# A change to a kernel

A Trainium2 kernel in raw Bass. Each change is traced through the code before it is run; then its result is given, and at the end why.

## The inputs

From the reference program:

~~~python
D_MODEL = 1024
BATCH = 1
SEQ = 2048
DEPTH = 1
ATTN_HEADS = 16
ATTN_KV_HEADS = 4
HEAD_DIM = 64
ATTN_WIDTH = ATTN_HEADS * HEAD_DIM
KV_WIDTH = ATTN_KV_HEADS * HEAD_DIM
WINDOW = 128
BLOCK = 128
REL_BUCKETS = 32
REL_MAX_DIST = 128
SSM_EXPAND = 2
SSM_WIDTH = SSM_EXPAND * D_MODEL
SSM_HEAD_DIM = 64
SSM_HEADS = SSM_WIDTH // SSM_HEAD_DIM
SSM_GROUPS = 4
SSM_HEADS_PER_GROUP = SSM_HEADS // SSM_GROUPS
SSM_STATE = 128
CONV_WIDTH = 4
CHUNK = 128
XBC_WIDTH = SSM_WIDTH + 2 * SSM_GROUPS * SSM_STATE
DT_MIN = 0.001
DT_MAX = 0.1
N_BRANCH = 2
IN_WIDTH = ATTN_WIDTH + 2 * KV_WIDTH + ATTN_WIDTH + SSM_WIDTH + XBC_WIDTH + SSM_HEADS + N_BRANCH * D_MODEL
EPS = 1e-6
kernel_name = "hybrid_swa_sink_ssd_gated_merge"
_drawn_inputs = setup_inputs
def setup_inputs(seed: int = 0) -> dict:
    key = jax.random.key(seed)
    ks = jax.random.split(key, 20)
    nrm = jax.random.normal
    L, D = DEPTH, D_MODEL
    dt0 = jnp.exp(jax.random.uniform(ks[12], (L, SSM_HEADS)) * (math.log(DT_MAX) - math.log(DT_MIN)) + math.log(DT_MIN))
    return {
        "x": nrm(ks[0], (BATCH, SEQ, D), jnp.float32),
        "c": nrm(ks[1], (BATCH, D), jnp.float32),
        "w_ada": nrm(ks[2], (L, D, 3 * D)) * (0.5 * D ** -0.5),
        "b_ada": 0.01 * nrm(ks[3], (L, 3 * D)),
        "norm_w": 1 + 0.02 * nrm(ks[4], (L, D)),
        "w_in": nrm(ks[5], (L, D, IN_WIDTH)) * D ** -0.5,
        "q_norm_w": 1 + 0.02 * nrm(ks[6], (L, HEAD_DIM)),
        "k_norm_w": 1 + 0.02 * nrm(ks[7], (L, HEAD_DIM)),
        "rel_bias": 0.5 * nrm(ks[8], (REL_BUCKETS, ATTN_HEADS)),
        "sinks": 0.5 * nrm(ks[9], (L, ATTN_HEADS)),
        "conv_w": nrm(ks[10], (L, CONV_WIDTH, XBC_WIDTH)) * CONV_WIDTH ** -0.5,
        "conv_b": 0.01 * nrm(ks[11], (L, XBC_WIDTH)),
        "dt_bias": dt0 + jnp.log(-jnp.expm1(-dt0)),
        "a_log": jnp.log(jax.random.uniform(ks[13], (L, SSM_HEADS), minval=1.0, maxval=16.0)),
        "d_skip": 1 + 0.1 * nrm(ks[14], (L, SSM_HEADS)),
        "ssm_norm_w": 1 + 0.02 * nrm(ks[15], (L, SSM_WIDTH)),
        "w_attn_proj": nrm(ks[16], (L, ATTN_WIDTH, D)) * ATTN_WIDTH ** -0.5,
        "w_ssm_proj": nrm(ks[17], (L, SSM_WIDTH, D)) * SSM_WIDTH ** -0.5,
        "w_out": nrm(ks[18], (L, D, D)) * D ** -0.5,
    }
def setup_inputs(seed=0):
    import zlib
    import numpy as np
    out = dict(_drawn_inputs(seed))
    spreads = {}
    factors = {'b_ada': 8.0,
     'norm_w': 8.0,
     'q_norm_w': 8.0,
     'k_norm_w': 8.0,
     'rel_bias': 7.942,
     'sinks': 200.0,
     'conv_b': 64.0,
     'd_skip': 200.0,
     'ssm_norm_w': 200.0}
    for name, (base, spread) in spreads.items():
        noise = np.random.default_rng([zlib.crc32(name.encode()), seed]).standard_normal(out[name].shape)
        drawn = base * np.exp(spread * noise) if base else spread * noise
        out[name] = __import__('jax').numpy.asarray(drawn.astype(out[name].dtype))
    for name, factor in factors.items():
        out[name] = (out[name] * factor).astype(out[name].dtype)
    return out
~~~

## The kernel

This version passes the check below. Parts that the changes do not touch are left out, as marked.

~~~python
import math
from contextlib import ExitStack
import numpy as np
import concourse.bass as bass
from concourse import mybir
F32, F32R, U32 = mybir.dt.float32, mybir.dt.float32r, mybir.dt.uint32
ALU, ACT, AX = mybir.AluOpType, mybir.ActivationFunctionType, mybir.AxisListType.X
P = 128
D = 1024
S = 2048
KT = D // P
H, KV, HD = 16, 4, 64
GRP = H // KV
SW, SH, SG, SN = 2048, 32, 4, 128
R = SH // SG
CW = 4
NBLK = S // P
# ... lines 18 to 20 left out
MM = 512
# ... lines 22 to 32 left out
NTILES = sum(k[2] for k in KINDS)
# ... lines 34 to 41 left out
def exists(n):
    return not isinstance(n, int) or n >= 0
# ... lines 44 to 50 left out
    return bass.AP(tensor=t.tensor, offset=offset, ap=ap)
def build(nc, a, out):
    scratch = {n: nc.dram_tensor("scr_" + n, (c * P, S), F32, kind="Internal").ap()
               for _, _, c, n in KINDS}
    scratch["attn"] = nc.dram_tensor("scr_attn", (D, S), F32, kind="Internal").ap()
    scratch["y"] = nc.dram_tensor("scr_y", (SW, S), F32, kind="Internal").ap()
    scratch["m"] = nc.dram_tensor("scr_m", (D, S), F32, kind="Internal").ap()
    scratch["rs"] = nc.dram_tensor("scr_rs", (SW // P, S), F32, kind="Internal").ap()
    scratch["rowcum"] = nc.dram_tensor("scr_rowcum", (NBLK * SH, P), F32, kind="Internal").ap()
    scratch["bias"] = nc.dram_tensor("scr_bias", (H, 2 * P), F32, kind="Internal").ap()
    with ExitStack() as ctx:
        def sb(n, s, d=F32):
            return ctx.enter_context(nc.sbuf_tensor(n, s, d))
        k = dict(
            ident=sb("ident", [P, P]), ones=sb("ones", [P, P]), headones=sb("headones", [P, P]),
            triu=sb("triu", [P, P]), tril=sb("tril", [P, P]), neg=sb("neg", [P, P]),
            negcur=sb("negcur", [P, P]),
            bias=sb("bias", [P, H, P]), sink=sb("sink", [P, H]),
# ... lines 69 to 71 left out
            dtb=sb("dtb", [SH, 1]), aneg=sb("aneg", [P, SH]), eps=sb("eps", [P, 1]),
        )
        setup(nc, a, scratch, k)
        with ExitStack() as hctx:
            h = [hctx.enter_context(nc.sbuf_tensor(n, [P, KT, S], F32R)) for n in ("h_hi", "h_lo")]
            normalise(nc, a, k, h)
            project(nc, a, scratch, k, h)
        with ExitStack() as dctx:
            dec = {n: dctx.enter_context(nc.sbuf_tensor("dec_" + n, [P, NBLK * SH], F32))
                   for n in ("dt", "cum", "toend", "chunk")}
            decays(nc, scratch, k, dec)
            mixers(nc, scratch, k, dec)
        merge(nc, a, scratch, k, out)
class Stage:
    def __init__(self, nc, name):
        self.nc, self.name, self.ctx = nc, name, ExitStack()
# ... lines 88 to 91 left out
    def sb(self, n, s, d=F32):
        return self.ctx.enter_context(self.nc.sbuf_tensor(f"{self.name}_{n}", s, d))
    def ps(self, n, s):
        return self.ctx.enter_context(self.nc.psum_tensor(f"{self.name}_psum_{n}", s, F32))
    def sem(self, n):
        return self.ctx.enter_context(self.nc.semaphore(f"{self.name}_{n}"))
    def block(self):
        return self.ctx.enter_context(self.nc.Block())
def setup(nc, a, scratch, k):
    with Stage(nc, "setup") as st:
# ... lines 102 to 110 left out
        small, onesem, wsem = st.sem("small_loaded"), st.sem("bias_in_loaded"), [st.sem("wada0_loaded"), st.sem("wada1_loaded")]
        consts = st.sem("consts_made")
        ctanh, silu, accd, modp, brp, brs, bst, bld, fin, al_e, chd, modd = [st.sem(n) for n in (
            "c_tanh", "c_silu", "ada_accumulated", "mod_product", "bias_rows_product", "bias_rows_copied",
            "bias_rows_stored", "skew_loaded", "columns_made", "a_exponential", "c_halved", "mod_made")]
        flipped, bias_made = st.sem("bias_flipped"), st.sem("bias_made")
# ... lines 117 to 228 left out
            nc.vector.tensor_scalar(k["gate"][:, :], mod[:, 2 * KT:3 * KT], 0.5, None, ALU.mult).then_inc(fin, 1)
# ... lines 230 to 236 left out
        x_loaded = [st.sem("x0_loaded"), st.sem("x1_loaded")]
# ... lines 238 to 249 left out
            def norm(t, b, j):
                act.wait_ge(x_loaded[b], 16 * j + 16)
                if exists(t - 2):
                    act.wait_ge(transposed, t - 1)
                nc.scalar.activation(xn[:, b, :], x[:, b, :], ACT.Square, accum_out=ss[:, b:b + 1]).then_inc(squares, 1)
                act.wait_ge(squares, t + 1)
                nc.scalar.activation(root[:, b:b + 1], ss[:, b:b + 1], ACT.Sqrt, bias=k["eps"][:, :], scale=1.0 / D).then_inc(rooted, 1)
                act.wait_ge(rstd_made, t + 1)
                nc.scalar.activation(xn[:, b, :], x[:, b, :], ACT.Copy, scale=rstd[:, b:b + 1]).then_inc(x_normed, 1)
                act.wait_ge(h_made, t + 1)
                nc.scalar.activation(h_hi[:, :, bass.ds(t * P, P)],
                                     h32[:, b, :].rearrange("p (k t) -> p k t", k=KT), ACT.Copy).then_inc(hi_made, 1)
# ... lines 262 to 269 left out
                    last = nc.tensor.transpose(tp[:, b, kk * P:(kk + 1) * P], xn[:, b, kk * P:(kk + 1) * P], k["ident"][:, :])
# ... lines 271 to 298 left out
        hi_made, lo_made, multiplied, squared, summed, res_begun, tapped, u_made, inverted, res_made, padded = [
            st.sem(n) for n in ("hi_made", "lo_made", "multiplied", "squared", "summed", "res_begun",
                                "tapped", "u_made", "inverted", "res_made", "padded")]
# ... lines 302 to 314 left out
        before = {}
# ... lines 316 to 416 left out
def decays(nc, scratch, k, dec):
    NCH = NBLK * SH
    TERMS = 8
    with Stage(nc, "decay") as st:
# ... lines 421 to 423 left out
        loaded, biased, turned, cumulated, v1, a1, stored, done = [st.sem(n) for n in (
# ... lines 425 to 427 left out
        def _(sp):
            sp.dma_start(dtt[:, :], scratch["dt"][0:SH, :]).then_inc(loaded, 16)
            sp.wait_ge(done, 1)
            sp.dma_start(scratch["rowcum"].rearrange("(m p) l -> p m l", p=P), rows[:, :, :]).then_inc(stored, 16)
            sp.wait_ge(stored, 16)
        @blk.tensor
        def _(pe):
            pe.wait_ge(biased, 1)
            for c in range(NBLK):
                last = nc.tensor.transpose(pt[:, c * SH:(c + 1) * SH], dtt[:, c * P:(c + 1) * P], k["ident"][0:SH, 0:SH])
            last.then_inc(turned, 1)
            pe.wait_ge(cumulated, 1)
            nc.tensor.matmul(pc[:, :], k["triu"][:, :], dta[:, :], start=True, stop=True)
            nc.tensor.matmul(pe_[:, :], k["ones"][:, :], dta[:, :], start=True, stop=True)
            for m in range(4):
                last = nc.tensor.matmul(pr[:, m, :], dta[:, m * P:(m + 1) * P], k["triu"][:, :], start=True, stop=True)
            last.then_inc(turned, 1)
        @blk.scalar
        def _(act):
            act.wait_ge(v1, 2)
            nc.scalar.activation(u[:, :], u[:, :], ACT.Exp, scale=-1.0).then_inc(a1, 1)
            act.wait_ge(turned, 2)
            nc.scalar.activation(dec["chunk"][:, :], pe_[:, :], ACT.Exp).then_inc(a1, 1)
            act.wait_ge(v1, 3 + 4 + TERMS + 3)
            nc.scalar.activation(dec["toend"][:, :], w[:, :], ACT.Exp).then_inc(a1, 1)
            act.wait_ge(a1, 3)
        @blk.vector
        def _(dve):
            dve.wait_ge(loaded, 16)
            nc.vector.tensor_scalar(dtt[:, :], dtt[:, :], k["dtb"][:, :], None, ALU.add).then_inc(biased, 1)
            dve.wait_ge(turned, 1)
            step = [0]
            def chain(ins):
                step[0] += 1
                ins.then_inc(v1, 1)
                dve.wait_ge(v1, step[0])
# ... lines 464 to 473 left out
            chain(nc.vector.scalar_tensor_tensor(w[:, :], w[:, :], 1.0, u[:, :], ALU.add, ALU.mult))
            chain(nc.vector.tensor_scalar(x[:, :], x[:, :], 0.0, None, ALU.max))
            chain(nc.vector.scalar_tensor_tensor(dec["dt"][:, :], w[:, :], 2.0, x[:, :], ALU.mult, ALU.add))
            assert step[0] == 3 + 4 + TERMS + 2
            nc.vector.tensor_tensor(dta[:, :].rearrange("p (c h) -> p c h", h=SH),
                                    dec["dt"][:, :].rearrange("p (c h) -> p c h", h=SH),
                                    k["aneg"][:, None, :].to_broadcast([P, NBLK, SH]), ALU.mult).then_inc(cumulated, 1)
            dve.wait_ge(turned, 2)
            nc.vector.tensor_copy(rows[:, :, :], pr[:, :, :]).then_inc(done, 1)
            nc.vector.tensor_copy(dec["cum"][:, :], pc[:, :]).then_inc(done, 1)
            dve.wait_ge(done, 2)
            dve.wait_ge(a1, 2)
            chain(nc.vector.tensor_tensor(w[:, :], pe_[:, :], dec["cum"][:, :], ALU.subtract))
def mixers(nc, scratch, k, dec):
    assert KV == SG
    G = SG
    XT = R * HD // P
    PAIRS = GRP // 2
    UNITS = 2 * G
    TURNS = NBLK // 2
    with Stage(nc, "mix") as st:
        q = st.sb("q", [P, 2, PAIRS, P]); za = st.sb("za", [P, 2, PAIRS, P]); vt = st.sb("vt", [HD, 2, P])
        bias_cur = st.sb("bias_cur", [P, H, P]); bias_prev = st.sb("bias_prev", [P, H, P])
        keys = [st.sb(f"keys{g}", [P, 2, P]) for g in range(G)]
        vals = [[st.sb(f"vals{g}_{s}", [P, HD]) for s in range(2)] for g in range(G)]
        sc = st.sb("sc", [P, 2, GRP, P]); sp_ = st.sb("sp", [P, GRP, P]); probs = st.sb("probs", [P, GRP, P])
        pcur = st.sb("pcur", [P, GRP, P]); pprev = st.sb("pprev", [P, GRP, P]); carrier = st.sb("carrier", [P, 1])
        mx = st.sb("mx", [P, 2, GRP]); nmx = st.sb("nmx", [P, 2, GRP]); es = st.sb("es", [P, 2, GRP])
# ... lines 502 to 508 stand in the diff
        y = st.sb("y", [P, 2, XT, P]); ysq = st.sb("ysq", [P, XT, P]); ysum = st.sb("ysum", [P, P])
        logs = st.sb("logs", [P, NBLK * G]); rs = st.sb("rs", [P, NBLK * G]); rs_rows = st.sb("rs_rows", [NBLK * G, P])
        p_xt = st.ps("xt", [P, XT, P]); p_cb = st.ps("cb", [P, 4, P]); p_y = st.ps("y", [P, XT, P]); p_st = st.ps("st", [P, R, HD])
        a_loaded = [st.sem(f"attention_in{b}_loaded") for b in range(2)]
        s_loaded = [st.sem(f"scan_in{b}_loaded") for b in range(2)]
        o_stored = [st.sem(f"o{b}_stored") for b in range(2)]
# ... lines 515 to 522 stand in the diff
                "sink_shifted", "exp_made", "sink_exp", "denominated", "inverted", "normalised", "p_turned", "p_copied", "cur_made",
                "prev_made", "weighed", "gated")]
        cb_made, x_turned, b_turned, b_copied, seg_made, masked, xdt_made, xend_made, row_exp, seg_exp, c_scaled, m_made, y_made, \
            states_made, decayed, state_new, skipped, z_gated, squared, halved, y_added, y_summed, logged, rstd_made, rs_turned, rs_copied = [st.sem(n) for n in (
                "cb_made", "x_turned", "b_turned", "b_copied", "seg_made", "masked", "xdt_made", "xend_made", "row_exp", "seg_exp",
                "c_scaled", "m_made", "y_made", "states_made", "decayed", "state_new", "skipped", "z_gated", "squared", "halved",
                "y_added", "y_summed", "logged", "rstd_made", "rs_turned", "rs_copied")]
# ... lines 530 to 537 stand in the diff
            with eng.Fori(1, TURNS - 1) as i:
                for m in range(UNITS):
                    step(i, m, UNITS)
            for m in range(UNITS):
                step(TURNS - 1, m, UNITS - 1 - m)
        def heads(t):
            return t.rearrange("q (half pair) k -> q half pair k", half=2)
        def loads(b, i, m):
            return i * (UNITS // 2) + (m // 2 + 1)
        @blk.sync
        def _(sp):
            def load_first(i, m):
                g, b, s = m % G, m % 2, m // G
                t = bass.ds((i * 2 + s) * P, P)
                src = scratch["rowcum"][bass.ds((i * 2 + s) * SH + g * R, R), :].rearrange("(o h) l -> o h l", o=1)
                sp.dma_start(row[:, b, :, :], src.to_broadcast([P, R, P])).then_inc(s_loaded[b], 16)
                sp.dma_start(bt[:, b, :], scratch["xbc"][SW + g * SN:SW + (g + 1) * SN, t]).then_inc(s_loaded[b], 16)
                sp.dma_start(ct[:, b, :], scratch["xbc"][SW + (SG + g) * SN:SW + (SG + g + 1) * SN, t]).then_inc(s_loaded[b], 16)
                sp.dma_start(q[:, b, :, :], scratch["q"][g * GRP * HD:(g + 1) * GRP * HD, t].rearrange("(c p) t -> p c t", p=P)).then_inc(a_loaded[b], 16)
# ... lines 557 to 567 stand in the diff
                             .rearrange("(c p) t -> p c t", p=P)).then_inc(za_loaded[b], 16)
            def step(i, m, left):
# ... lines 570 to 592 stand in the diff
            for s in range(2):
                for g in range(G):
                    r0 = (s * G + g) * TURNS
                    sp.dma_start(to[s, g], rs_rows[r0:r0 + TURNS, None, :].to_broadcast([TURNS, XT, P])).then_inc(rs_stored, 16)
            sp.wait_ge(rs_stored, 16 * 2 * G)
            for b in range(2):
                sp.wait_ge(o_stored[b], 16 * NBLK * G // 2)
                sp.wait_ge(y_stored[b], 16 * NBLK * G // 2)
        @blk.tensor
# ... lines 602 to 609 stand in the diff
                        pe.wait_ge(prev_biased, n - G)
                    else:
                        pe.wait_ge(cur_biased, n)
                both = exists(n - G)
                for h in range(GRP):
                    half, pair = h % 2, h // 2
                    r = slice(HD * half, HD * half + HD)
                    if both:
                        last = nc.tensor.matmul(score[:, half, pair, :, :], q[r, b, pair, :], keys[g][r, :, :], start=True, stop=True)
# ... lines 619 to 625 stand in the diff
                if exists(n - 1):
                    pe.wait_ge(p_copied, n)
# ... lines 628 to 637 stand in the diff
                if both:
                    pe.wait_ge(prev_made, n + 1 - G)
                for half in range(2):
                    to = p_av[HD * half:HD * half + HD, 0:PAIRS, :]
                    hs = slice(PAIRS * half, PAIRS * half + PAIRS)
                    last = nc.tensor.matmul(to, vals[g][s][:, :], pcur[:, hs, :], start=True, stop=not both)
# ... lines 644 to 698 stand in the diff
        def _(act):
# ... lines 700 to 717 stand in the diff
                    last = nc.scalar.activation(sc[:, b, h, :], sc[:, b, h, :], ACT.Exp, bias=nmx[:, b, h:h + 1], accum_out=den[:, b, h:h + 1])
# ... lines 719 to 739 stand in the diff
            act.wait_ge(logged, 1)
            nc.scalar.activation(rs[:, :], logs[:, :], ACT.Exp, scale=-0.5).then_inc(rstd_made, 1)
            act.wait_ge(rs_turned, 1)
            nc.scalar.activation(rs_rows[:, :], p_cb[0:NBLK * G, 0, :], ACT.Copy).then_inc(rs_copied, 1)
        @blk.gpsimd
        def _(pool):
            def end_inputs(i, m):
                n, g, b, s = i * UNITS + m, m % G, m % 2, m // G
                pool.wait_ge(ready, 1)
                pool.wait_ge(xdt_made, n + 1)
                if exists(n - 2):
                    pool.wait_ge(states_made, n - 1)
# ... lines 752 to 764 stand in the diff
                    pool.wait_ge(weighed, n)
                if m == 0:
                    nc.gpsimd.tensor_tensor(carrier[:, :], k["ones"][:, 0:1], k["ones"][:, 0:1], ALU.add)
                if exists(n - G):
                    nc.gpsimd.affine_select(out=pprev[:, :, :], in_=probs[:, :, :], compare_op=ALU.is_gt, fill=0.0, base=0,
# ... lines 770 to 793 stand in the diff
                    dve.wait_ge(cur_biased, n + 1)
                    dve.wait_ge(prev_biased, n + 1 - G)
                    nc.vector.tensor_tensor(sc[:, b, :, :], sc[:, b, :, :], sp_[:, :, :], ALU.max).then_inc(chosen, 1)
                    dve.wait_ge(chosen, n + 1 - G)
                dve.wait_ge(cur_biased, n + 1)
                nc.vector.tensor_reduce(mx[:, b, :], sc[:, b, :, :], AX, ALU.max).then_inc(maxed, 1)
                dve.wait_ge(maxed, n + 1)
                mxv, nmv, esv = (t[:, b, :].rearrange("q (half pair) -> q half pair", half=2) for t in (mx, nmx, es))
                sink = k["sink"][:, hs].rearrange("q (pair half) -> q half pair", half=2)
                nc.vector.tensor_tensor(mxv, mxv, sink, ALU.max).then_inc(sink_maxed, 1)
# ... lines 804 to 841 stand in the diff
                nc.vector.tensor_tensor(cx[:, b, :, :], cx[:, b, :, :], ct[:, b, None, :].to_broadcast([P, R, P]), ALU.mult).then_inc(c_scaled, 1)
# ... lines 843 to 881 stand in the diff
def merge(nc, a, scratch, k, out):
    HALF = S // 2
    PASSES = [(half, what) for half in range(2) for what in ("attn", "y0", "y1")] + [(0, "out"), (1, "out")]
# ... lines 885 to 889 left out
    with Stage(nc, "merge") as st:
        a_raw = st.sb("a_raw", [P, 2, HALF]); rs_row = st.sb("rs_row", [P, 2, HALF])
        rs_loaded = [st.sem(f"rs{b}_loaded") for b in range(2)]
# ... lines 893 to 901 left out
        w_loaded = [st.sem(f"w{b}_loaded") for b in range(2)]
        a_loaded = [st.sem(f"a{b}_loaded") for b in range(2)]
        side_loaded = [st.sem(f"side{b}_loaded") for b in range(2)]
        prev_loaded = [st.sem(f"prev{b}_loaded") for b in range(2)]
        stored = [st.sem(f"res{b}_stored") for b in range(2)]
        a_normed, w_hi_made, w_lo_made, a_hi_made, a_lo_made, multiplied, gated, out_gated, turned, res_made = [st.sem(n) for n in (
# ... lines 908 to 926 left out
        def _(sp):
            def chunk(c, b, h, p, j):
# ... lines 929 to 998 left out
                        last = nc.tensor.transpose(tok[:, b, t, :], prev[:, b, t * P:(t + 1) * P], k["ident"][:, :])
# ... lines 1000 to 1012 left out
            def step(n, b, h, p, j):
                if not (isinstance(n, int) and n == LAST):
                    if exists(n - 1):
                        act.wait_ge(multiplied, n)
                    high_w(1 - b, h + b)
                if p + 1 < len(PASSES):
                    high_a(n + KT, b, h + KT // 2, p + 1, j)
                if PASSES[p][1] == "out":
                    act.wait_ge(multiplied, n + 1)
                    nc.scalar.activation(prev[:, b, :], acc[:, b, :], ACT.Copy, scale=k["gate"][:, bass.ds(j, 1)]).then_inc(out_gated, 1)
# ... lines 1023 to 1047 left out
            def step(n, b, h, p, j):
                what = PASSES[p][1]
                if not (isinstance(n, int) and n == LAST):
                    low_w(n + 1, 1 - b)
                if p + 1 < len(PASSES):
                    norm_a(n + KT, b, h + KT // 2, p + 1, j)
                    low_a(n + KT, b, h + KT // 2, p + 1, j)
                dve.wait_ge(side_loaded[b], 16 * h + 16)
                if exists(n - 2):
                    dve.wait_ge(stored[b], 16 * h)
                if what == "out":
                    dve.wait_ge(turned, n - (OUT0 - 1))
                    nc.vector.tensor_tensor(res[:, b, :], tok[:, b, :, :].rearrange("p t c -> p (t c)"), side[:, b, :], ALU.add).then_inc(res_made, 1)
                    return
                dve.wait_ge(multiplied, n + 1)
                if what == "attn":
                    nc.vector.tensor_tensor(res[:, b, :], acc[:, b, :], side[:, b, :], ALU.mult).then_inc(res_made, 1)
                    return
                nc.vector.tensor_tensor(res[:, b, :], acc[:, b, :], side[:, b, :], ALU.mult).then_inc(gated, 1)
                seen = NJ * (1 + PASSES[p][0])
                dve.wait_ge(gated, n - (seen - 1))
                dve.wait_ge(prev_loaded[b], 16 * (h - (seen // 2 - 1)))
                nc.vector.tensor_tensor(res[:, b, :], res[:, b, :], prev[:, b, :], ALU.add).then_inc(res_made, 1)
# ... lines 1071 to 1078 left out
def columns(v, copies=1):
# ... lines 1080 to 1110 left out
~~~

## The check

Each version is built for the chip and then run in the instruction-level simulator with its race detector on. The run must end, and the outputs must be finite and agree with the reference within bounds. A version can fail by a data race, a semaphore race, a deadlock, NaN or inf, wrong values, a read of memory that it has not written, or a refusal by the build. The simulator fills memory that was never written with NaN and refuses most reads of bytes that still belong to an earlier tile. The race detector takes semaphore waits and drains, with what follows from them, as order. Queue order serves between TensorE's matmuls and transposes, except in the row-tile case below; on another engine it does not order a compute instruction's write after an earlier compute instruction's read, whatever the distance. It also counts as data races, when nothing orders them, two engines on one PSUM bank and 32-partition quadrant, reads included; two matmuls from different row tiles of one tiling mode into one bank and quadrant; and two Pool instructions in which different Q7 cores both read or both write the same 16 partitions, the cores being counted from each operand's start partition. A wait on an engine's compute instruction covers its earlier compute instructions. Most reads of SBUF or PSUM bytes last written under another tensor's name are refused, padding included.

## Change 1, to the kernel above

~~~diff
--- before.py
+++ after.py
@@ -502,7 +502,7 @@
         den = st.sb("den", [P, 2, GRP]); rden = st.sb("rden", [P, 2, GRP]); o = st.sb("o", [P, 2, PAIRS, P])
         score = st.ps("score", [P, 2, PAIRS, 2, P])
         p_pt = st.ps("pt", [P, GRP, P]); p_av = st.ps("av", [P, 4, P])
-        bt = st.sb("bt", [P, 2, P]); ct = st.sb("ct", [P, 2, P]); xt = st.sb("xt", [P, 2, XT, P]); zt = st.sb("zt", [P, 2, XT, P])
+        bt = st.sb("bt", [P, 2, P]); ct = st.sb("ct", [P, 2, P]); xt = st.sb("xt", [P, 4, XT, P]); zt = st.sb("zt", [P, 2, XT, P])
         row = st.sb("row", [P, 2, R, P]); seg = st.sb("seg", [P, 2, R, P]); cx = st.sb("cx", [P, 2, R, P])
         cbm = st.sb("cbm", [P, 2, P]); btok = st.sb("btok", [P, 2, P]); xdt = st.sb("xdt", [P, 2, R, HD]); xend = st.sb("xend", [P, 2, R, HD])
         state = [st.sb(f"state{g}", [P, R, HD]) for g in range(G)]
@@ -515,8 +515,9 @@
         y_stored = [st.sem(f"y{b}_stored") for b in range(2)]
         za_loaded = [st.sem(f"attention_gate{b}_loaded") for b in range(2)]
         x_loaded = [st.sem(f"scan_values{b}_loaded") for b in range(2)]
+        zm_loaded = [st.sem(f"scan_gate{b}_loaded") for b in range(2)]
         rs_stored = st.sem("rs_stored")
-        A_LOADS, S_LOADS, X_LOADS = 4 * 16, 3 * 16, 2 * 16
+        A_LOADS, S_LOADS = 4 * 16, 3 * 16
         ready, scored, v_turned, v_made, cur_biased, prev_biased, chosen, maxed, sink_maxed, negated, sink_shifted, exp_made, sink_exp, \
             denominated, inverted, normalised, p_turned, p_copied, cur_made, prev_made, weighed, gated = [st.sem(n) for n in (
                 "ready", "scored", "v_turned", "v_made", "cur_biased", "prev_biased", "chosen", "maxed", "sink_maxed", "negated",
@@ -530,8 +531,9 @@
         blk = st.block()
         p_sums = p_cb[:, 2, 0:NBLK * G].rearrange("p (s g i) -> p s g i", s=2, g=G)
         b_psum = p_st[:, 0:P // HD, :].rearrange("p r d -> p (r d)")
+        v_psum = p_st[:, P // HD, :]
         def ahead(i, m, by):
-            return (i, m + by) if m + by < UNITS else (i + 1, m + by - UNITS)
+            return i + (m + by) // UNITS, (m + by) % UNITS
         def steps(eng, step):
             for m in range(UNITS):
                 step(0, m, UNITS)
@@ -557,11 +559,11 @@
                 sp.dma_start(keys[g][0:HD, s, :], scratch["k"][g * HD:(g + 1) * HD, t]).then_inc(a_loaded[b], 16)
                 sp.dma_start(keys[g][HD:P, s, :], scratch["k"][g * HD:(g + 1) * HD, t]).then_inc(a_loaded[b], 16)
                 sp.dma_start(vt[:, b, :], scratch["v"][g * HD:(g + 1) * HD, t]).then_inc(a_loaded[b], 16)
-            def load_values(i, m):
+                sp.dma_start(xt[:, m % 4, :, :], scratch["xbc"][g * R * HD:(g + 1) * R * HD, t].rearrange("(c p) t -> p c t", p=P)).then_inc(x_loaded[b], 16)
+            def load_scan_gate(i, m):
                 g, b, s = m % G, m % 2, m // G
-                t, xr = bass.ds((i * 2 + s) * P, P), slice(g * R * HD, (g + 1) * R * HD)
-                sp.dma_start(xt[:, b, :, :], scratch["xbc"][xr, t].rearrange("(c p) t -> p c t", p=P)).then_inc(x_loaded[b], 16)
-                sp.dma_start(zt[:, b, :, :], scratch["zm"][xr, t].rearrange("(c p) t -> p c t", p=P)).then_inc(x_loaded[b], 16)
+                sp.dma_start(zt[:, b, :, :], scratch["zm"][g * R * HD:(g + 1) * R * HD, bass.ds((i * 2 + s) * P, P)]
+                             .rearrange("(c p) t -> p c t", p=P)).then_inc(zm_loaded[b], 16)
             def load_gate(i, m):
                 g, b, s = m % G, m % 2, m // G
                 sp.dma_start(za[:, b, :, :], scratch["za"][g * GRP * HD:(g + 1) * GRP * HD, bass.ds((i * 2 + s) * P, P)]
@@ -570,23 +572,23 @@
                 n, g, b, s = i * UNITS + m, m % G, m % 2, m // G
                 t = bass.ds((i * 2 + s) * P, P)
                 if left >= 2:
-                    sp.wait_ge(b_turned, n + 1)
-                    sp.wait_ge(seg_made, n + 1)
+                    sp.wait_ge(v_turned, n + 1)
+                    sp.wait_ge(seg_exp, n + 1)
                     sp.wait_ge(c_scaled, n + 1)
                     load_first(*ahead(i, m, 2))
                 sp.wait_ge(ready, 1)
-                sp.wait_ge(z_gated, n + 1)
-                sp.dma_start(scratch["y"][g * R * HD:(g + 1) * R * HD, t].rearrange("(c p) t -> p c t", p=P), y[:, b, :, :]).then_inc(y_stored[b], 16)
-                if left >= 2:
-                    load_values(*ahead(i, m, 2))
                 sp.wait_ge(gated, n + 1)
                 sp.dma_start(scratch["attn"][g * GRP * HD:(g + 1) * GRP * HD, t].rearrange("(c p) t -> p c t", p=P), o[:, b, :, :]).then_inc(o_stored[b], 16)
                 if left >= 2:
                     load_gate(*ahead(i, m, 2))
+                sp.wait_ge(z_gated, n + 1)
+                sp.dma_start(scratch["y"][g * R * HD:(g + 1) * R * HD, t].rearrange("(c p) t -> p c t", p=P), y[:, b, :, :]).then_inc(y_stored[b], 16)
+                if left >= 2:
+                    load_scan_gate(*ahead(i, m, 2))
             for m in range(2):
                 load_first(0, m)
-                load_values(0, m)
                 load_gate(0, m)
+                load_scan_gate(0, m)
             steps(sp, step)
             sp.wait_ge(rs_copied, 1)
             to = scratch["rs"].rearrange("(g c) (i s t) -> s g i c t", c=XT, s=2, t=P)
@@ -602,8 +604,6 @@
         def _(pe):
             def scores(i, m):
                 n, g, b, s = i * UNITS + m, m % G, m % 2, m // G
-                if exists(n - 2):
-                    pe.wait_ge(gated, n - 1)
                 pe.wait_ge(a_loaded[b], A_LOADS * loads(b, i, m))
                 if exists(n - 1):
                     if exists(n - 1 - G):
@@ -619,7 +619,25 @@
                     else:
                         last = nc.tensor.matmul(score[:, half, pair, s, :], q[r, b, pair, :], keys[g][r, s, :], start=True, stop=True)
                 last.then_inc(scored, 1)
-                nc.tensor.transpose(p_av[:, 2, 0:HD], vt[:, b, :], k["ident"][0:HD, 0:HD]).then_inc(v_turned, 1)
+            def prepare(i, m):
+                n, b = i * UNITS + m, m % 2
+                pe.wait_ge(s_loaded[b], S_LOADS * loads(b, i, m))
+                if exists(n - 1):
+                    pe.wait_ge(masked, n)
+                nc.tensor.matmul(p_cb[:, 0, :], bt[:, b, :], ct[:, b, :], start=True, stop=True).then_inc(cb_made, 1)
+                if exists(n - 1):
+                    pe.wait_ge(xdt_made, n)
+                pe.wait_ge(x_loaded[b], 16 * loads(b, i, m))
+                for c in range(XT):
+                    last = nc.tensor.transpose(p_xt[:, c, :], xt[:, m % 4, c, :], k["ident"][:, :])
+                last.then_inc(x_turned, 1)
+                if exists(n - 2):
+                    pe.wait_ge(state_new, n + (G - 1))
+                elif exists(n - 1):
+                    pe.wait_ge(b_copied, n)
+                    pe.wait_ge(v_made, n)
+                nc.tensor.transpose(b_psum, bt[:, b, :], k["ident"][:, :]).then_inc(b_turned, 1)
+                nc.tensor.transpose(v_psum, vt[:, b, :], k["ident"][0:HD, 0:HD]).then_inc(v_turned, 1)
             def turn_p(i, m):
                 n, b = i * UNITS + m, m % 2
                 pe.wait_ge(normalised, n + 1)
@@ -628,10 +646,26 @@
                 for h in range(GRP):
                     last = nc.tensor.transpose(p_pt[:, h, :], sc[:, b, h, :], k["ident"][:, :])
                 last.then_inc(p_turned, 1)
-            def weigh(i, m, more):
+            def outputs(i, m, more):
+                n, g, b = i * UNITS + m, m % G, m % 2
+                pe.wait_ge(xdt_made, n + 1)
+                pe.wait_ge(m_made, n + 1)
+                pe.wait_ge(c_scaled, n + 1)
+                pe.wait_ge(state_new, n + 1)
+                if exists(n - 1):
+                    pe.wait_ge(skipped, n)
+                for r in range(R):
+                    to = p_y[HD * (r % 2):HD * (r % 2) + HD, r // 2, :]
+                    nc.tensor.matmul(to, xdt[:, b, r, :], seg[:, b, r, :], start=True, stop=False)
+                    last = nc.tensor.matmul(to, state[g][:, r, :], cx[:, b, r, :], start=False, stop=True)
+                last.then_inc(y_made, 1)
+                pe.wait_ge(b_copied, n + (2 if more else 1))
+                pe.wait_ge(v_made, n + (2 if more else 1))
+                pe.wait_ge(xend_made, n + 1)
+                nc.tensor.matmul(p_st[:, :, :], btok[:, b, :], xend[:, b, :, :], start=True, stop=True).then_inc(states_made, 1)
+            def weigh(i, m):
                 n, g, s = i * UNITS + m, m % G, m // G
                 both = exists(n - G)
-                pe.wait_ge(v_made, n + (2 if more else 1))
                 if exists(n - 1):
                     pe.wait_ge(gated, n)
                 pe.wait_ge(cur_made, n + 1)
@@ -644,55 +678,26 @@
                     if both:
                         last = nc.tensor.matmul(to, vals[g][1 - s][:, :], pprev[:, hs, :], start=False, stop=True)
                 last.then_inc(weighed, 1)
-            def prepare(i, m):
-                n, b = i * UNITS + m, m % 2
-                pe.wait_ge(s_loaded[b], S_LOADS * loads(b, i, m))
-                if exists(n - 1):
-                    pe.wait_ge(masked, n)
-                nc.tensor.matmul(p_cb[:, 0, :], bt[:, b, :], ct[:, b, :], start=True, stop=True).then_inc(cb_made, 1)
-                if exists(n - 1):
-                    pe.wait_ge(xdt_made, n)
-                pe.wait_ge(x_loaded[b], X_LOADS * loads(b, i, m))
-                for c in range(XT):
-                    last = nc.tensor.transpose(p_xt[:, c, :], xt[:, b, c, :], k["ident"][:, :])
-                last.then_inc(x_turned, 1)
-                if exists(n - 1):
-                    pe.wait_ge(state_new, n + G)
-                nc.tensor.transpose(b_psum, bt[:, b, :], k["ident"][:, :]).then_inc(b_turned, 1)
-            def outputs(i, m):
-                n, g, b = i * UNITS + m, m % G, m % 2
-                pe.wait_ge(xdt_made, n + 1)
-                pe.wait_ge(m_made, n + 1)
-                pe.wait_ge(c_scaled, n + 1)
-                pe.wait_ge(state_new, n + 1)
-                if exists(n - 1):
-                    pe.wait_ge(skipped, n)
-                for r in range(R):
-                    to = p_y[HD * (r % 2):HD * (r % 2) + HD, r // 2, :]
-                    nc.tensor.matmul(to, xdt[:, b, r, :], seg[:, b, r, :], start=True, stop=False)
-                    last = nc.tensor.matmul(to, state[g][:, r, :], cx[:, b, r, :], start=False, stop=True)
-                last.then_inc(y_made, 1)
-                pe.wait_ge(b_copied, n + 1)
-                pe.wait_ge(xend_made, n + 1)
-                nc.tensor.matmul(p_st[:, :, :], btok[:, b, :], xend[:, b, :, :], start=True, stop=True).then_inc(states_made, 1)
-            def norm(i, m, more):
+            def norm(i, m, after):
                 n = i * UNITS + m
                 pe.wait_ge(y_added, n + 1)
-                if more:
-                    pe.wait_ge(masked, n + 2)
+                pe.wait_ge(masked, n + 1 + after)
                 nc.tensor.matmul(p_sums[:, m // G, m % G, bass.ds(i, 1)], ysum[:, :], k["ones"][:, 0:1], start=True, stop=True).then_inc(y_summed, 1)
             def step(i, m, left):
-                outputs(i, m)
                 turn_p(i, m)
-                if left:
-                    scores(*ahead(i, m, 1))
-                    prepare(*ahead(i, m, 1))
-                weigh(i, m, left)
-                norm(i, m, left)
+                outputs(i, m, left)
+                weigh(i, m)
+                if exists(i * UNITS + m - 1):
+                    norm(*ahead(i, m, -1), 2 if left else 1)
+                if left >= 2:
+                    scores(*ahead(i, m, 2))
+                    prepare(*ahead(i, m, 2))
             pe.wait_ge(ready, 1)
-            scores(0, 0)
-            prepare(0, 0)
+            for m in range(2):
+                scores(0, m)
+                prepare(0, m)
             steps(pe, step)
+            norm(TURNS - 1, UNITS - 1, 0)
             pe.wait_ge(rstd_made, 1)
             nc.tensor.transpose(p_cb[0:NBLK * G, 0, :], rs[:, :], k["ident"][:, :]).then_inc(rs_turned, 1)
         @blk.scalar
@@ -700,18 +705,21 @@
             def copies(i, m):
                 n, g, b, s = i * UNITS + m, m % G, m % 2, m // G
                 act.wait_ge(v_turned, n + 1)
-                nc.scalar.activation(vals[g][s][:, :], p_av[:, 2, 0:HD], ACT.Copy).then_inc(v_made, 1)
+                nc.scalar.activation(vals[g][s][:, :], v_psum, ACT.Copy).then_inc(v_made, 1)
                 act.wait_ge(b_turned, n + 1)
                 nc.scalar.activation(btok[:, b, :], b_psum, ACT.Copy).then_inc(b_copied, 1)
-                act.wait_ge(seg_made, n + 1)
-                nc.scalar.activation(seg[:, b, :, :], seg[:, b, :, :], ACT.Exp).then_inc(seg_exp, 1)
-            def row_exponential(i, m):
-                n, b = i * UNITS + m, m % 2
+            def exponentials(i, m):
+                n, g, b, s = i * UNITS + m, m % G, m % 2, m // G
                 act.wait_ge(s_loaded[b], S_LOADS * loads(b, i, m))
                 if exists(n - 2):
                     act.wait_ge(y_made, n - 1)
                 nc.scalar.activation(cx[:, b, :, :], row[:, b, :, :], ACT.Exp).then_inc(row_exp, 1)
-            def step(i, m, left):
+                for r in range(R):
+                    last = nc.scalar.activation(seg[:, b, r, :], row[:, b, r, :], ACT.Relu, scale=-1.0, bias=dec["cum"][:, bass.ds((i * 2 + s) * SH + (g * R + r), 1)])
+                last.then_inc(seg_made, 1)
+                act.wait_ge(seg_made, n + 1)
+                nc.scalar.activation(seg[:, b, :, :], seg[:, b, :, :], ACT.Exp, scale=-1.0).then_inc(seg_exp, 1)
+            def probabilities(i, m):
                 n, b = i * UNITS + m, m % 2
                 act.wait_ge(negated, n + 1)
                 for h in range(GRP):
@@ -719,21 +727,36 @@
                 last.then_inc(exp_made, 1)
                 act.wait_ge(sink_shifted, n + 1)
                 nc.scalar.activation(es[:, b, :], es[:, b, :], ACT.Exp).then_inc(sink_exp, 1)
-                if left:
-                    row_exponential(*ahead(i, m, 1))
+                act.wait_ge(inverted, n + 1)
+                act.wait_ge(exp_made, n + 1)
+                for h in range(GRP):
+                    last = nc.scalar.activation(sc[:, b, h, :], sc[:, b, h, :], ACT.Copy, scale=rden[:, b, h:h + 1])
+                last.then_inc(normalised, 1)
+            def square(i, m):
+                n, b = i * UNITS + m, m % 2
+                act.wait_ge(z_gated, n + 1)
+                if exists(n - 1):
+                    act.wait_ge(y_added, n)
+                nc.scalar.activation(ysq[:, :, :], y[:, b, :, :], ACT.Square).then_inc(squared, 1)
+            def step(i, m, left):
+                n, b = i * UNITS + m, m % 2
                 act.wait_ge(p_turned, n + 1)
                 if exists(n - 1):
                     act.wait_ge(cur_made, n)
                 nc.scalar.activation(probs[:, :, :], p_pt[:, :, :], ACT.Copy).then_inc(p_copied, 1)
-                act.wait_ge(z_gated, n + 1)
                 if exists(n - 1):
-                    act.wait_ge(halved, n)
-                nc.scalar.activation(ysq[:, :, :], y[:, b, :, :], ACT.Square).then_inc(squared, 1)
+                    square(*ahead(i, m, -1))
                 if left:
-                    copies(*ahead(i, m, 1))
-            row_exponential(0, 0)
+                    exponentials(*ahead(i, m, 1))
+                    probabilities(*ahead(i, m, 1))
+                if left >= 2:
+                    copies(*ahead(i, m, 2))
             copies(0, 0)
+            exponentials(0, 0)
+            probabilities(0, 0)
+            copies(0, 1)
             steps(act, step)
+            square(TURNS - 1, UNITS - 1)
             act.wait_ge(y_summed, NBLK * G)
             act.wait_ge(masked, NBLK * G)
             nc.scalar.activation(logs[:, :], p_cb[:, 2, 0:NBLK * G], ACT.Ln, bias=k["eps"][:, :], scale=1.0 / (R * HD)).then_inc(logged, 1)
@@ -752,13 +775,8 @@
                 nc.gpsimd.tensor_tensor(xend[:, b, :, :], xdt[:, b, :, :],
                                         dec["toend"][:, bass.ds((i * 2 + s) * SH + g * R, R)][:, :, None].to_broadcast([P, R, HD]),
                                         ALU.mult).then_inc(xend_made, 1)
-            def step(i, m, left):
-                n, g, b, s = i * UNITS + m, m % G, m % 2, m // G
-                pool.wait_ge(ready, 1)
-                pool.wait_ge(y_made, n + 1)
-                nc.gpsimd.tensor_tensor(state[g][:, :, :], state[g][:, :, :],
-                                        dec["chunk"][:, bass.ds((i * 2 + s) * SH + g * R, R)][:, :, None].to_broadcast([P, R, HD]),
-                                        ALU.mult).then_inc(decayed, 1)
+            def masks(i, m):
+                n = i * UNITS + m
                 pool.wait_ge(ready, 1)
                 pool.wait_ge(p_copied, n + 1)
                 if exists(n - 1):
@@ -770,24 +788,51 @@
                                             pattern=[[0, GRP], [-1, P]], channel_multiplier=1).then_inc(prev_made, 1)
                 nc.gpsimd.affine_select(out=pcur[:, :, :], in_=probs[:, :, :], compare_op=ALU.is_ge, fill=0.0, base=0,
                                         pattern=[[0, GRP], [1, P]], channel_multiplier=-1).then_inc(cur_made, 1)
+            def sum_squares(i, m):
+                n = i * UNITS + m
                 pool.wait_ge(squared, n + 1)
                 nc.gpsimd.tensor_tensor(ysq[:, 0:XT // 2, :], ysq[:, 0:XT // 2, :], ysq[:, XT // 2:XT, :], ALU.add).then_inc(halved, 1)
                 pool.wait_ge(halved, n + 1)
                 if exists(n - 1):
                     pool.wait_ge(y_summed, n)
                 nc.gpsimd.tensor_tensor(ysum[:, :], ysq[:, 0, :], ysq[:, 1, :], ALU.add).then_inc(y_added, 1)
+            def decay(i, m):
+                n, g, s = i * UNITS + m, m % G, m // G
+                pool.wait_ge(ready, 1)
+                pool.wait_ge(y_made, n + 1)
+                nc.gpsimd.tensor_tensor(state[g][:, :, :], state[g][:, :, :],
+                                        dec["chunk"][:, bass.ds((i * 2 + s) * SH + g * R, R)][:, :, None].to_broadcast([P, R, HD]),
+                                        ALU.mult).then_inc(decayed, 1)
+            def step(i, m, left):
+                masks(i, m)
+                if exists(i * UNITS + m - 1):
+                    sum_squares(*ahead(i, m, -1))
                 if left:
                     end_inputs(*ahead(i, m, 1))
+                decay(i, m)
             end_inputs(0, 0)
             steps(pool, step)
+            sum_squares(TURNS - 1, UNITS - 1)
             pool.wait_ge(y_added, NBLK * G)
         @blk.vector
         def _(dve):
-            def softmax_in(i, m):
+            def scan_inputs(i, m):
+                n, g, b, s = i * UNITS + m, m % G, m % 2, m // G
+                dve.wait_ge(cb_made, n + 1)
+                nc.vector.tensor_tensor(cbm[:, b, :], p_cb[:, 0, :], k["triu"][:, :], ALU.mult).then_inc(masked, 1)
+                dve.wait_ge(x_turned, n + 1)
+                if exists(n - 2):
+                    dve.wait_ge(xend_made, n - 1)
+                    dve.wait_ge(y_made, n - 1)
+                nc.vector.tensor_tensor(xdt[:, b, :, :], p_xt[:, :, :].rearrange("p c (h d) -> p (c h) d", d=HD),
+                                        dec["dt"][:, bass.ds((i * 2 + s) * SH + g * R, R)][:, :, None].to_broadcast([P, R, HD]), ALU.mult).then_inc(xdt_made, 1)
+            def maxima(i, m):
                 n, g, b, s = i * UNITS + m, m % G, m % 2, m // G
                 hs = slice(g * GRP, (g + 1) * GRP)
                 bcv, bpv = (t[:, hs, :].rearrange("q (pair half) k -> q half pair k", half=2) for t in (bias_cur, bias_prev))
                 dve.wait_ge(scored, n + 1)
+                if exists(n - 2):
+                    dve.wait_ge(p_turned, n - 1)
                 nc.vector.tensor_tensor(heads(sc[:, b, :, :]), score[:, :, :, s, :], bcv, ALU.add).then_inc(cur_biased, 1)
                 if exists(n - G):
                     nc.vector.tensor_tensor(heads(sp_[:, :, :]), score[:, :, :, 1 - s, :], bpv, ALU.add).then_inc(prev_biased, 1)
@@ -804,38 +849,13 @@
                 dve.wait_ge(sink_maxed, n + 1)
                 nc.vector.tensor_scalar(nmx[:, b, :], mx[:, b, :], -1.0, None, ALU.mult).then_inc(negated, 1)
                 nc.vector.tensor_tensor(esv, sink, mxv, ALU.subtract).then_inc(sink_shifted, 1)
-            def softmax_out(i, m):
+            def denominators(i, m):
                 n, b = i * UNITS + m, m % 2
                 dve.wait_ge(exp_made, n + 1)
                 dve.wait_ge(sink_exp, n + 1)
                 nc.vector.tensor_tensor(den[:, b, :], den[:, b, :], es[:, b, :], ALU.add).then_inc(denominated, 1)
                 dve.wait_ge(denominated, n + 1)
                 nc.vector.reciprocal(rden[:, b, :], den[:, b, :]).then_inc(inverted, 1)
-                dve.wait_ge(inverted, n + 1)
-                nc.vector.tensor_tensor(sc[:, b, :, :], sc[:, b, :, :], rden[:, b, :, None].to_broadcast([P, GRP, P]), ALU.mult).then_inc(normalised, 1)
-            def gate(i, m):
-                n, b = i * UNITS + m, m % 2
-                dve.wait_ge(weighed, n + 1)
-                dve.wait_ge(za_loaded[b], 16 * loads(b, i, m))
-                if exists(n - 2):
-                    dve.wait_ge(o_stored[b], 16 * (i * (UNITS // 2) + m // 2))
-                nc.vector.tensor_tensor(o[:, b, :, :], p_av[:, 0:PAIRS, :], za[:, b, :, :], ALU.mult).then_inc(gated, 1)
-            def segments(i, m):
-                n, g, b, s = i * UNITS + m, m % G, m % 2, m // G
-                dve.wait_ge(s_loaded[b], S_LOADS * loads(b, i, m))
-                if exists(n - 2):
-                    dve.wait_ge(y_made, n - 1)
-                for r in range(R):
-                    last = nc.vector.tensor_scalar(seg[:, b, r, :], row[:, b, r, :], dec["cum"][:, bass.ds((i * 2 + s) * SH + (g * R + r), 1)], 0.0,
-                                                   ALU.subtract, ALU.min)
-                last.then_inc(seg_made, 1)
-                dve.wait_ge(cb_made, n + 1)
-                nc.vector.tensor_tensor(cbm[:, b, :], p_cb[:, 0, :], k["triu"][:, :], ALU.mult).then_inc(masked, 1)
-                dve.wait_ge(x_turned, n + 1)
-                if exists(n - 2):
-                    dve.wait_ge(xend_made, n - 1)
-                nc.vector.tensor_tensor(xdt[:, b, :, :], p_xt[:, :, :].rearrange("p c (h d) -> p (c h) d", d=HD),
-                                        dec["dt"][:, bass.ds((i * 2 + s) * SH + g * R, R)][:, :, None].to_broadcast([P, R, HD]), ALU.mult).then_inc(xdt_made, 1)
             def scaled(i, m):
                 n, b = i * UNITS + m, m % 2
                 dve.wait_ge(row_exp, n + 1)
@@ -843,39 +863,54 @@
                 dve.wait_ge(seg_exp, n + 1)
                 dve.wait_ge(masked, n + 1)
                 nc.vector.tensor_tensor(seg[:, b, :, :], seg[:, b, :, :], cbm[:, b, None, :].to_broadcast([P, R, P]), ALU.mult).then_inc(m_made, 1)
-            def outputs(i, m):
+            def skip(i, m):
                 n, g, b = i * UNITS + m, m % G, m % 2
                 dve.wait_ge(y_made, n + 1)
-                dve.wait_ge(x_loaded[b], X_LOADS * loads(b, i, m))
+                dve.wait_ge(x_loaded[b], 16 * loads(b, i, m))
                 if exists(n - 2):
                     dve.wait_ge(squared, n - 1)
                     dve.wait_ge(y_stored[b], 16 * (i * (UNITS // 2) + m // 2))
                 for c in range(XT):
-                    last = nc.vector.scalar_tensor_tensor(y[:, b, c, :], xt[:, b, c, :], k["dskip"][:, g * XT + c:g * XT + c + 1], p_y[:, c, :],
+                    last = nc.vector.scalar_tensor_tensor(y[:, b, c, :], xt[:, m % 4, c, :], k["dskip"][:, g * XT + c:g * XT + c + 1], p_y[:, c, :],
                                                           ALU.mult, ALU.add)
                 last.then_inc(skipped, 1)
-                dve.wait_ge(skipped, n + 1)
-                nc.vector.tensor_tensor(y[:, b, :, :], y[:, b, :, :], zt[:, b, :, :], ALU.mult).then_inc(z_gated, 1)
+            def new_state(i, m):
+                n, g = i * UNITS + m, m % G
                 dve.wait_ge(states_made, n + 1)
                 dve.wait_ge(decayed, n + 1)
                 nc.vector.tensor_tensor(state[g][:, :, :], state[g][:, :, :], p_st[:, :, :], ALU.add).then_inc(state_new, 1)
+            def gate(i, m):
+                n, b = i * UNITS + m, m % 2
+                dve.wait_ge(weighed, n + 1)
+                dve.wait_ge(za_loaded[b], 16 * loads(b, i, m))
+                if exists(n - 2):
+                    dve.wait_ge(o_stored[b], 16 * (i * (UNITS // 2) + m // 2))
+                nc.vector.tensor_tensor(o[:, b, :, :], p_av[:, 0:PAIRS, :], za[:, b, :, :], ALU.mult).then_inc(gated, 1)
+            def gate_scan(i, m):
+                n, b = i * UNITS + m, m % 2
+                dve.wait_ge(skipped, n + 1)
+                dve.wait_ge(zm_loaded[b], 16 * loads(b, i, m))
+                nc.vector.tensor_tensor(y[:, b, :, :], y[:, b, :, :], zt[:, b, :, :], ALU.mult).then_inc(z_gated, 1)
             def step(i, m, left):
-                softmax_out(i, m)
-                outputs(i, m)
                 if left:
-                    segments(*ahead(i, m, 1))
-                    softmax_in(*ahead(i, m, 1))
+                    scan_inputs(*ahead(i, m, 1))
+                    maxima(*ahead(i, m, 1))
+                skip(i, m)
+                new_state(i, m)
                 gate(i, m)
                 if left:
+                    denominators(*ahead(i, m, 1))
                     scaled(*ahead(i, m, 1))
+                gate_scan(i, m)
             for g in range(G):
                 nc.vector.memset(state[g][:, :, :], 0.0).then_inc(state_new, 1)
             nc.vector.tensor_tensor(bias_cur[:, :, :], k["bias"][:, :, :], k["neg"][:, None, :].to_broadcast([P, H, P]), ALU.add).then_inc(ready, 1)
             nc.vector.tensor_tensor(bias_prev[:, :, :], k["bias"][:, :, :], k["negcur"][:, None, :].to_broadcast([P, H, P]), ALU.add).then_inc(ready, 1)
             dve.wait_ge(state_new, G)
             dve.wait_ge(ready, 2)
-            segments(0, 0)
-            softmax_in(0, 0)
+            scan_inputs(0, 0)
+            maxima(0, 0)
+            denominators(0, 0)
             scaled(0, 0)
             steps(dve, step)
             dve.wait_ge(state_new, G + NBLK * G)
~~~

### Trace

1. The hunks, in order.
   - `xt` goes from 2 slots to 4 (+4 KiB a partition).
   - `zm_loaded` is new and `X_LOADS` goes.
   - `v_psum = p_st[:, 2, :]` is new, and `ahead` uses floor division.
   - Sync: the x load moves into `load_first`, `load_scan_gate` is new, and the waits become `v_turned`, `seg_exp`, `c_scaled`.
   - PE: `scores` loses its `gated` wait. `prepare` runs two units ahead and turns v into the `p_st` bank. `norm` trails by one unit.
   - ACT: takes over the segment subtraction (Relu, then Exp) and the normalisation, and runs `square` one unit late.
   - Pool: reordered, with `sum_squares` late.
   - DVE: split into `scan_inputs`, `maxima`, `skip`, `new_state`, `gate`, `denominators`, `scaled`, `gate_scan`.

2. Indices. `ahead(i, 0, -1)` gives `i + (-1)//8 = i - 1` and unit 7; `ahead(i, 7, 2)` gives `i + 1`, 1. NBLK*G is 64 units. `m % 4` runs consistently over turns because 8 is a multiple of 4. All uses of `X_LOADS` shown are replaced. These hold.

3. Bank of `p_st` (8*64 fp32, one bank): do PE, ACT and DVE meet there?
   - `prepare(n)` runs in PE step n-2, after `outputs(n-2)`, which waited `b_copied` and `v_made` at n, so ACT has copied units up to n-1.
   - `state_new >= n+3` equals 4 memsets plus units 0..n-2, so DVE's read of the last sums is over.
   - For n = 1, `b_copied` and `v_made` at 1 serve.
   - The states matmul of unit n waits `b_copied` and `v_made` at n+2, the last unit at n+1, so 64 both for units 62 and 63.
   - ACT's next copy needs `v_turned` n+3, issued after the `state_new` wait.
   - No two engines overlap.

4. The transposes of b (128 rows) and v (64 rows) now follow each other into that bank without a wait. Are these different row tiles of one mode? The v operand starts at partition 0 with 64 rows and the b operand fills all 128, so the tiling modes differ, and their columns are disjoint. The stated conflict is between row tiles of one mode, so this is not one. The `score` matmuls, which do use two 64-row tiles, keep a bank per half.

5. Bank of `p_cb`: DVE reads column block 0 and `norm` writes block 2. `norm(n-1)` in step n waits `masked >= n+2`, so units up to n+1 are read, and no newer `cb_made` has been issued; `prepare(n+2)` follows. In step 62, `norm(61)` waits 64; in step 63, `norm(62, after=1)` waits 64; the final `norm(63, 0)` waits 64. ACT's final read waits `y_summed` and `masked` at 64.

6. `p_xt` is rewritten after `xdt_made >= n`, `p_y` after `skipped >= n`, `p_av` after `gated >= n`, `p_pt` after `p_copied >= n`. The removed `gated` wait in `scores` guarded the v transpose into `p_av`, which is gone; q is guarded by `v_turned` at the load.

7. Loads. `load_first(n+2)` at sync step n overwrites `row`, `bt`, `ct`, `q`, `vt` of unit n. `v_turned >= n+1` covers all PE reads, `seg_exp` covers both ACT reads of `row`, `c_scaled` covers DVE's read of `ct`. `keys[g][s]` was last read by scores of unit n-2. `xt` slot (n+2)%4 belonged to unit n-2: `c_scaled >= n+1` comes from `scaled(n)` in DVE step n-1, behind `skip(n-1)`, so `skip(n-2)` is done.

8. Does the early x load confuse `x_loaded[b]`? `skip(n)` may wait for 16*loads while unit n+2's DMA is adding. The n+2 DMA is issued after `v_turned >= n+1`, and `prepare(n)` waited the full count of unit n before that. The Trainium skill's DMA page warns of two in-flight DMAs sharing a count; here the earlier one has landed in full, so only its increments meet the threshold.

9. DVE's own write-after-read on `cbm[b]`: `scaled(n-2)` reads it and `scan_inputs(n)` writes it with only `cb_made >= n+1` before. Does that order them? `prepare(n)` follows `outputs(n-2)`, which waited `m_made >= n-1`, the reader itself. Ordered.

10. `sc[b]`: `maxima(n)` waits `p_turned >= n-1`, which follows `normalised`, hence ACT's uses of `nmx`, `es`, `rden` and both `mx` readers (ACT waited `negated` and `sink_shifted`). DVE's read of `es` has a `denominated` wait. `sp_` is read by `chosen`, which is waited. ACT's in-place Copy waits `exp_made` and `inverted`.

11. `seg`, `cx`: ACT writes after `y_made >= n-1`; the in-place Exp waits `seg_made`. Value: Relu(cum - row), then exp(-that) = exp(min(row - cum, 0)), the old value. By the Trainium skill's ScalarE page, ACTIVATE computes func(scale*in + bias) with per-partition operands, so bias and scale as `[P, 1]` are legal. `xdt[b]`, `xend[b]`, `btok[b]` and `vals` keep readers behind `xend_made`/`y_made`, `states_made` and PE order. `ysq` waits `y_added >= n`; `y[b]` waits `squared` and `y_stored`; `ysum` waits `y_summed`.

12. Waits removed with old blocks: DVE's `s_loaded` for `ct` is replaced through `row_exp >= n+1`, made after ACT waited `s_loaded`. `weigh` lost `v_made`, but `outputs` ahead of it waits it.

13. Deadlock, first trip. PE does scores and prepare of 0; prepare(1) wants `masked` 1, `xdt_made` 1, `b_copied` 1, `v_made` 1. DVE does `scan_inputs(0)`, `maxima(0)`, then `denominators(0)` wanting `exp_made` 1. ACT copies 0, exponentiates, gets `inverted` 1, then copies(1). PE step 0: `outputs(0)` wants `b_copied` 2, made; Pool gives `xend_made` 1 and `cur_made` 1. `prepare(2)` wants `state_new` 5: states 0 and decay 0, where Pool first wants `xdt_made` 2 from DVE step 0's opening. It runs.

14. Middle step n. ACT step n needs `p_turned` n+1 and `z_gated` n (DVE step n-1). Pool's `sum_squares(n-1)` needs `y_summed` n-1, from PE step n-1. `norm(n-1)` needs `y_added` n and `masked` n+2, opening work of DVE step n. `scores(n+2)` needs sync step n, which needs `z_gated` n and `c_scaled` n+1, both in DVE step n-1. No cycle appears. End: square(63), sum_squares(63), norm(63), then Ln at 64.

15. The riskiest new accesses are the v transpose in the `p_st` bank, closed by `pe.wait_ge(state_new, n + (G - 1))` with `b_copied`/`v_made` in `outputs`, and the four-slot `xt`, closed by `sp.wait_ge(c_scaled, n + 1)`. Nothing traced fails; the forecast is a pass, with the back-to-back b and v transposes of step 4 the main residue.

Verdict before the run: it passes the check (chance of passing: 83 in 100).

### Result

The version passed the check.

## Why change 1 passed

A near version failed with a data race:

~~~text
PsumBankConflict: PSUM bank conflict (core 0): Activation READ(mix_psum_st) and the earlier PE WRITE(mix_psum_st) both use PSUM bank 7, partitions 0-31, and nothing orders them: the earlier instruction is PE instruction #7622 and engine Activation is only synchronized with PE instructions through #7621.
Prior Instruction I-3833 :  PE Matmult out=[dt.float32@mix_psum_st_set:[[512, 128], [1, 128]]] in=[dt.float32@ident_set:[[128, 128], [1, 128]], dt.float32@mix_bt_set:[[256, 128], [1, 128]]] start_tensor_calc=True stop_tensor_calc=True is_transpose=True tile_size=(128, 128) tile_position=(0, 0)  update:S[mix_b_turned]++1
[cut]
~~~

From that version to this one (the hunks that bear on the fault; 7 others are left out):

~~~diff
--- before.py
+++ after.py
@@ -573,5 +573,5 @@
                 t = bass.ds((i * 2 + s) * P, P)
                 if left >= 2:
-                    sp.wait_ge(b_turned, n + 1)
+                    sp.wait_ge(v_turned, n + 1)
                     sp.wait_ge(seg_exp, n + 1)
                     sp.wait_ge(c_scaled, n + 1)
@@ -637,6 +637,6 @@
                     pe.wait_ge(b_copied, n)
                     pe.wait_ge(v_made, n)
+                nc.tensor.transpose(b_psum, bt[:, b, :], k["ident"][:, :]).then_inc(b_turned, 1)
                 nc.tensor.transpose(v_psum, vt[:, b, :], k["ident"][0:HD, 0:HD]).then_inc(v_turned, 1)
-                nc.tensor.transpose(b_psum, bt[:, b, :], k["ident"][:, :]).then_inc(b_turned, 1)
             def turn_p(i, m):
                 n, b = i * UNITS + m, m % 2
~~~

The riskiest place is the bank of `p_st`, where `prepare` now puts both the turned b and the turned v, and ACT copies v first. The order of the two transposes keeps it right: `b_psum` with `b_turned` is issued first, `v_psum` with `v_turned` second. ACT's first act in `copies` is `act.wait_ge(v_turned, n + 1)`. By the check's rule, a wait on an engine's compute instruction covers its earlier compute instructions, so the b transpose is also finished before ACT reads.

The near version issued v first and b second. Its message names PE #7622, the I-3833 transpose of `mix_bt` that updates `mix_b_turned`, while Activation was synchronised only through #7621, likely the v transpose. So ACT's read of `mix_psum_st`, likely of `v_psum`, met the b write in bank 7. Disjoint columns do not help: the message and the Trainium skill's PSUM page both count bank and quadrant.

The next write to the bank is held back by `pe.wait_ge(b_copied, n + (2 if more else 1))`, its `v_made` twin and the `state_new` wait. Since v now comes last, sync's `sp.wait_ge(v_turned, n + 1)` covers the reads of both `bt` and `vt`.

The trace in hindsight. The forecast was right. Step 3 takes up the deciding bank, and its counts recount: `state_new` n+3 is 4 memsets plus units 0 to n-2, and units 62 and 63 both wait 64.

But step 3's "No two engines overlap" never tested ACT's v copy against the b transpose of the same unit; it uses its waits, ACT's `v_turned` among them, only against earlier and later writes. Step 15 names the right bank, yet credits it to the `state_new`, `b_copied` and `v_made` waits and omits the order of `b_turned` before `v_turned`. Step 7 does use `v_turned` as covering all PE reads, which rests on that order.

The pass settles step 4's residue in the simulator: the back-to-back transposes raised nothing. The chip was not run.

To carry over. When two products of one engine are moved into one PSUM bank and quadrant, and nothing holds the second back until the read is done, check that the reader waits on the later-issued write before its first read; a wait on the first alone leaves the second racing the read, even at disjoint columns.
